# A change to a kernel

A Trainium2 kernel in Tile. Each change is traced through the code before it is run; then its result is given, and at the end why.

## The inputs

From the reference program:

~~~python
D_MODEL = 1024
BATCH = 1
SEQ = 512
DEPTH = 1
GRID_W = 64
CTX_LEN = 256
NA_HEAD_DIM = 64
N_NA_HEADS = (D_MODEL // 2) // NA_HEAD_DIM
NA_WIDTH = N_NA_HEADS * NA_HEAD_DIM
NA_WIN_H = 8
NA_WIN_W = 16
NA_QBLOCK_W = 16
NA_KSPAN_W = NA_QBLOCK_W + NA_WIN_W
ROPE_BASE = 10000.0
HG_DK = 128
HG_DV = 128
N_HG_HEADS = (D_MODEL // 2) // HG_DV
HG_KEY_WIDTH = N_HG_HEADS * HG_DK
HG_WIDTH = N_HG_HEADS * HG_DV
HG_CHUNK = 32
MIX_WIDTH = NA_WIDTH + HG_WIDTH
IN_COLS = 3 * NA_WIDTH + 3 * HG_KEY_WIDTH + 2 * HG_WIDTH
N_EXPERTS = 16
EC_CAPACITY_FACTOR = 2
D_EXPERT = ((8 * D_MODEL // 3 + 63) // 64) * 64
RMS_EPS = 1e-6
kernel_name = 'hybrid_na_hgrn2_ec_diffusion_block'
_drawn_inputs = setup_inputs
def setup_inputs(seed: int = 0) -> dict:
    key = jax.random.key(seed)
    ks = jax.random.split(key, 19)
    nrm = jax.random.normal
    d = D_MODEL
    f32 = jnp.float32
    return {
        'x': nrm(ks[0], (BATCH, SEQ, d), f32),
        'c': nrm(ks[1], (BATCH, d), f32),
        'ctx': nrm(ks[2], (BATCH, CTX_LEN, d), f32),
        'c_ctx': nrm(ks[3], (d,), f32),
        'w_mod': 0.5 * d ** -0.5 * nrm(ks[4], (DEPTH, d, 6 * d), f32),
        'b_mod': 0.01 * nrm(ks[5], (DEPTH, 6 * d), f32),
        'g_pre1': 1.0 + 0.05 * nrm(ks[6], (DEPTH, d), f32),
        'g_post1': 1.0 + 0.05 * nrm(ks[7], (DEPTH, d), f32),
        'g_pre2': 1.0 + 0.05 * nrm(ks[8], (DEPTH, d), f32),
        'g_post2': 1.0 + 0.05 * nrm(ks[9], (DEPTH, d), f32),
        'w_in': d ** -0.5 * nrm(ks[10], (DEPTH, d, IN_COLS), f32),
        'w_out': MIX_WIDTH ** -0.5 * nrm(ks[11], (DEPTH, MIX_WIDTH, d), f32),
        'na_rpb': 0.1 * nrm(ks[12], (DEPTH, N_NA_HEADS, 2 * NA_WIN_H - 1, 2 * NA_WIN_W - 1), f32),
        'hg_lb_logits': 0.5 * nrm(ks[13], (DEPTH + 1, HG_KEY_WIDTH), f32),
        'hg_norm': 1.0 + 0.05 * nrm(ks[14], (DEPTH, HG_DV), f32),
        'w_router': d ** -0.5 * nrm(ks[15], (DEPTH, d, N_EXPERTS), f32),
        'w_gate': d ** -0.5 * nrm(ks[16], (DEPTH, N_EXPERTS, d, D_EXPERT), f32),
        'w_up': d ** -0.5 * nrm(ks[17], (DEPTH, N_EXPERTS, d, D_EXPERT), f32),
        'w_down': D_EXPERT ** -0.5 * nrm(ks[18], (DEPTH, N_EXPERTS, D_EXPERT, d), f32),
    }
def setup_inputs(seed=0):
    import zlib
    import numpy as np
    out = dict(_drawn_inputs(seed))
    spreads = {}
    factors = {'g_post2': 3.807, 'na_rpb': 3.149}
    for name, (base, spread) in spreads.items():
        noise = np.random.default_rng([zlib.crc32(name.encode()), seed]).standard_normal(out[name].shape)
        drawn = base * np.exp(spread * noise) if base else spread * noise
        out[name] = jnp.asarray(drawn.astype(out[name].dtype))
    for name, factor in factors.items():
        out[name] = (out[name] * factor).astype(out[name].dtype)
    return out
~~~

## The kernel

This version passes the check below. Parts that the changes do not touch are left out, as marked.

~~~python
from contextlib import ExitStack
import numpy as np
import concourse.bass as bass
import concourse.tile as tile
from concourse import mybir
from concourse._compat import with_exitstack
F32 = mybir.dt.float32
F32R = mybir.dt.float32r
U32 = mybir.dt.uint32
I32 = mybir.dt.int32
AF = mybir.ActivationFunctionType
OP = mybir.AluOpType
PSUM = bass.MemoryType.PSUM
D = 1024
KT = D // 128
SEQ = 512
CTX = 256
NT = SEQ + CTX
GW = 64
NCB = 4
HG = 4
CH = 32
NE = 16
CAP = 64
DE = 2752
EPS = 1e-6
BIG = 1e30
COLS = {"qn": 0, "kn": 512, "vn": 1024, "qh": 1536, "zf": 2048, "zb": 2560, "ih": 3072, "gh": 3584}
C_ID = 0
C_RC = 128
C_RS = C_RC + 512
C_WIN = C_RS + 512
C_RST = C_WIN + 96
C_MF = C_RST + 512
C_MB = C_MF + 128
C_XF = C_MB + 128
C_XB = C_XF + 192
C_IOTA = C_XB + 192
NCONST = C_IOTA + 64
N_SMALL = 48
def constants():
    c = np.zeros((128, NCONST), np.float32)
    p = np.arange(128)
    c[:, C_ID:C_ID + 128] = np.eye(128, dtype=np.float32)
    t = np.arange(SEQ)
    inv = (np.float32(10000.0) ** (-np.arange(0, 32, 2, dtype=np.float32) / np.float32(32))).astype(np.float32)
    dd = p % 64
    pos = np.where((dd < 32)[:, None], (t // GW)[None, :], (t % GW)[None, :]).astype(np.float32)
    ang = (pos * inv[dd % 16][:, None]).astype(np.float32)
    c[:, C_RC:C_RC + 512] = np.cos(ang)
    sgn = np.where(dd % 32 < 16, -1.0, 1.0).astype(np.float32)
    c[:, C_RS:C_RS + 512] = np.sin(ang) * sgn[:, None]
    qq = p % 16
    for v, (j, c0) in enumerate(((0, 0), (1, 8), (3, 32))):
        q = 16 * j + qq
        w0 = np.clip(q - 8, 0, GW - 16)
        kc = c0 + np.arange(32)
        inw = (kc[None, :] >= w0[:, None]) & (kc[None, :] < w0[:, None] + 16)
        c[:, C_WIN + 32 * v:C_WIN + 32 * v + 32] = np.where(inw, 0.0, BIG)
    c[:, C_RST:C_RST + 512] = (np.arange(512) % CH != 0)[None, :]
    s = p[:, None]
    k = p[None, :]
    same = s // CH == k // CH
    c[:, C_MF:C_MF + 128] = same & (s <= k)
    c[:, C_MB:C_MB + 128] = same & (s >= k)
    sb = (p // CH)[:, None]
    f = [(i, 1) for i in (1, 2, 3)] + [(i, 2) for i in (2, 3)] + [(3, 3)]
    b = [(0, 3)] + [(i, 2) for i in (0, 1)] + [(i, 1) for i in (0, 1, 2)]
    for n, (i, dist) in enumerate(f):
        c[:, C_XF + 32 * n:C_XF + 32 * n + 32] = sb == i - dist
    for n, (i, dist) in enumerate(b):
        c[:, C_XB + 32 * n:C_XB + 32 * n + 32] = sb == i + dist
    c[:, C_IOTA:C_IOTA + 64] = np.arange(64)[None, :]
    return c
def earlier():
    p = np.arange(128)
    r, q = (p // 16)[:, None], p[:, None]
    rt, qt = (p // 16)[None, :], p[None, :]
    m = [rt <= r] * 3 + [qt < q] + [rt < r] * 3
    return np.stack(m, axis=1).astype(np.float32)
def token_order():
    p = np.arange(128)
    return np.concatenate([(p // 16) * GW + 16 * j + p % 16 for j in range(4)])
@with_exitstack
def moe_block(ctx: ExitStack, tc: tile.TileContext, I, out, dbg=None):
    nc = tc.nc
    dbg = dbg or {}
    V, S, G, T = nc.vector, nc.scalar, nc.gpsimd, nc.tensor
    def pool(name, bufs=1, side=None, space=None):
        kw = {"reuse_waits": "tile"}
        if side:
            kw["side"] = side
        if space:
            kw["space"] = space
        cm = tc.tile_pool(name=name, bufs=bufs, **kw)
        return cm, cm.__enter__()
    def close(cm):
        cm.__exit__(None, None, None)
    dram = tc.dram_tile
    NSLOT = 17
    heap_cm, heap = pool("heap", side="left")
    def big(shape, name, dt=F32):
        return heap.tile(list(shape), dt, name=name, tag="h8", bufs=NSLOT)
    ps = ctx.enter_context(tc.tile_pool(name="ps", bufs=1, space=PSUM))
    def pst(shape, tag, bufs):
        return ps.tile(list(shape), F32, name=tag, tag=tag, bufs=bufs)
    def mmt(shape=(128, 512)):
        return pst(shape, "mm", 2)
    def aux(shape=(128, 512)):
        return pst(shape, "aux", 4)
    def otl(shape=(128, 512)):
        return pst(shape, "o", 2)
    side, side2 = [], []
    def tick(n=1, of=side):
        for _ in range(n):
            while of:
                try:
                    next(of[0])
                    break
                except StopIteration:
                    of.pop(0)
    def slot(n=3):
        tick(n)
        tick(1, side2)
    def drain():
        while side2:
            tick(1, side2)
        while side:
            tick()
    cst_cm, cst = pool("cst", side="left")
    cc = cst.tile([128, NCONST], F32, name="cc")
    small = cst.tile([128, N_SMALL], F32, name="small")
    nc.sync.dma_start(small, I["small"])
    nc.sync.dma_start(cc[:, 0:128], I["consts"][:, 0:128])
    ident = cc[:, C_ID:C_ID + 128]
    pm05 = cst.tile([128, 8], F32, name="pm05")
    G.memset(pm05, -0.5)
    sc32 = cst.tile([128, KT, 32], F32, name="sc32")
    G.memset(sc32, 0.0)
    zero1 = cst.tile([128, 1], F32, name="zero1")
    G.memset(zero1, 0.0)
    zero = zero1.to_broadcast([128, 256])
    one1 = cst.tile([128, 1], F32, name="one1")
# ... lines 144 to 147 left out
    onec = cst.tile([128, 2], F32, name="onec")
    G.memset(onec, 0.0)
    G.memset(onec[0:64, 1:2], 1.0)
    thirty = cst.tile([128, 2], F32, name="thirty")
    G.memset(thirty, D ** 0.5)
    G.memset(thirty[64:128, 0:1], 1.0)
    def rnorm_of(ss0, ss1, rs):
        V.tensor_scalar(rs, ss0, ss1, D * EPS, op0=OP.add, op1=OP.add)
        G.tensor_tensor(rs, rs, pm05[:, 0:1], op=OP.pow)
    def rstd_of(ss, rs, n, of=D):
        V.tensor_scalar(rs, ss, 1.0 / of, EPS, op0=OP.mult, op1=OP.add)
        G.tensor_tensor(rs, rs, pm05[:, 0:n], op=OP.pow)
    e_cm, ep = pool("early", side="right")
    xt = []
    def load_x(i):
        if i % 2 == 0:
            load_x.two = big((128, 2, D), f"x{i}")
        x = load_x.two[:, i % 2]
        src = I["x"][i * 128:(i + 1) * 128, :] if i < 4 else I["ctx"][(i - 4) * 128:(i - 3) * 128, :]
        nc.sync.dma_start(x, src)
        xt.append(x)
# ... lines 169 to 177 left out
    def load(u):
        if u < len(ulist):
            name, half = ulist[u]
            c0 = COLS[name] + 256 * half
            raws[u] = big((128, KT, 256), "wraw")
            nc.sync.dma_start(raws[u], I["w_in"][:, c0:c0 + 256].rearrange("(k p) c -> p k c", p=128))
    def split(u):
        if u < len(ulist):
            raw = raws.pop(u)
            hi = big((128, KT, 256), "whi", F32R)
            lo = big((128, KT, 256), "wlo", F32R)
            S.activation(hi, raw, AF.Copy)
            V.tensor_sub(lo, raw, hi.bitcast(F32))
            wparts[u] = hi, lo
    def begin(u):
        split(u + 1)
        load(u + 2)
        return wparts.pop(u)
    load(0)
    sgc = cst.tile([128, 16], F32, name="sgc")
# ... lines 198 to 200 left out
    ss = cst.tile([128, 6], F32, name="ss")
    rs = cst.tile([128, 6], F32, name="rs")
    junk = ep.tile([128, D], F32, name="junk")
    def norm_x(i):
        S.activation(junk, xt[i], AF.Square, accum_out=ss[:, i:i + 1])
        rstd_of(ss[:, i:i + 1], rs[:, i:i + 1], 1)
        V.tensor_scalar(xt[i], xt[i], rs[:, i:i + 1], None, op0=OP.mult)
    def load_half(b):
        wm = []
        for k in range(KT):
            if k % 2 == 0:
                wm2 = big((128, 2, 2, 512), "wm")
            wm.append(wm2[:, k % 2])
            nc.sync.dma_start(wm[k], I["w_mod"][k * 128:(k + 1) * 128, 0:2048].rearrange(
                "p (n c) -> p n c", n=2)[:, :, 512 * b:512 * b + 512])
        return wm
    def mod_half(pm, wm, k):
        for n in range(4):
            T.matmul(pm[32 * n:32 * n + 32, :], sc32[:, k, :], wm[k][:, n // 2, (n % 2) * 256:(n % 2) * 256 + 256],
                     start=(k == 0), stop=(k == KT - 1), tile_position=(0, 32 * n))
# ... lines 221 to 227 left out
    xT = [ep.tile([128, NT], F32, name=f"xT{k}") for k in range(KT)]
    for k in range(KT):
        pl = aux()
        for i in range(4):
            T.transpose(pl[:, i * 128:(i + 1) * 128], xt[i][:, k * 128:(k + 1) * 128], ident)
        S.activation(xT[k][:, 0:512], pl, AF.Copy)
        mod_half(pms[0], wms[0], k)
    for i in range(4, 6):
        load_x(i)
    load(2)
    nc.sync.dma_start(cc[:, 128:], I["consts"][:, 128:])
    modT = cst.tile([128, 2, 16], F32, name="modT")
    hs = cst.tile([128, 2, 8], F32, name="hs")
    def mod_columns(b, pm):
        m1 = ep.tile([128, 256], F32, name=f"m1{b}")
        V.tensor_copy(m1, pm)
        pt = aux((128, 2, 2, 2, 32))
        for q in range(2):
            T.transpose(pt[:, q].rearrange("p v n s -> p (v n s)"), m1[:, q * 128:(q + 1) * 128], ident)
        for s in range(2):
            def at(a):
                return a.rearrange("p (v b n q) -> p b v q n", v=2, b=2, n=2)[:, b]
            for v in range(2):
                V.tensor_add(at(modT[:, s])[:, v], pt[:, :, v, :, s], at(small[:, 24:40])[:, v])
            k = slice(4 * b, 4 * b + 4)
            V.scalar_tensor_tensor(hs[:, s, k], modT[:, s, 8:16][:, k], 1.0, small[:, 16:24][:, k], op0=OP.add, op1=OP.mult)
    hl = [[big((128, 4, 512), f"hl{i}{g}", F32R) for g in range(2)] for i in range(2)]
    hc = [big((128, 8, 256), f"hc{i}", F32R) for i in range(2)]
    def hT(i, k, t0, t1):
        if t0 < 512:
            return hl[i][k // 4][:, k % 4, t0:t1]
        return hc[i][:, k, t0 - 512:t1 - 512]
    def modulated(s, ks, t0, t1):
        for k in ks:
            x = xT[k][:, t0:t1]
            V.tensor_scalar(x, x, hs[:, s, k:k + 1], modT[:, s, k:k + 1], op0=OP.mult, op1=OP.add)
        for k in ks:
            x = xT[k][:, t0:t1]
            S.activation(hT(0, k, t0, t1), x, AF.Copy)
            V.tensor_sub(hT(1, k, t0, t1), x, hT(0, k, t0, t1).bitcast(F32))
    gate = big((128, 4, HG, 128), "gate")
    p2 = [[mmt((128, 2, 256)) for _ in range(2)], [aux((128, 2, 256)) for _ in range(2)]]
    def w2(u):
        return wparts[u]
    def gates(u, k):
        for n, (wx, hx) in enumerate(((0, 0), (1, 0), (0, 1))):
            for t in range(4):
                T.matmul(p2[u][t // 2][:, t % 2], hT(hx, k, t * 128, t * 128 + 128), w2(u)[wx][:, k, :],
                         start=(k == 0 and n == 0 and t % 2 == 0), stop=(k == KT - 1 and n == 2),
                         skip_group_check=True)
# ... lines 278 to 310 left out
    lb = cst.tile([128, HG], F32, name="lb")
    omlb = cst.tile([128, HG], F32, name="omlb")
    lt = cst.tile([128, 4, HG], F32, name="lt")
# ... lines 314 to 321 left out
    def feat(w, f, t0, t1):
        p = mmt((128, t1 - t0))
        a = slice(f * 128, f * 128 + 128)
        n = 0
        for k in range(KT):
            for wx, hx in ((0, 0), (0, 1), (1, 0)):
                T.matmul(p, w[wx][:, k, a], hT(hx, k, t0, t1), start=(n == 0), stop=(n == 3 * KT - 1))
                n += 1
        return p
    def toks(w, t0, p):
        n = 0
        for k in range(KT):
            for wx, hx in ((0, 0), (0, 1), (1, 0)):
                T.matmul(p, hT(hx, k, t0, t0 + 128), w[wx][:, k, :], start=(n == 0), stop=(n == 3 * KT - 1))
                n += 1
# ... lines 337 to 339 left out
    def mod_rest(rows):
        for b in range(2):
            part = big((128, 2048), "part")
            for k in range(KT):
                wm = big((128, 2048), "wm")
                nc.sync.dma_start(wm, I["w_mod"][k * 128:(k + 1) * 128, 2048 * (b + 1):2048 * (b + 2)])
                for c in range(0, 2048, 512):
                    c = slice(c, c + 512)
                    if k == 0:
                        V.tensor_scalar(part[:, c], wm[:, c], sc32[:, k, 0:1], None, op0=OP.mult)
                    else:
                        V.scalar_tensor_tensor(part[:, c], wm[:, c], sc32[:, k, 0:1], part[:, c],
                                               op0=OP.mult, op1=OP.add)
# ... lines 353 to 360 left out
            nc.gpsimd.dma_start(modd[b], r[0:97:32])
    g_cm, gp = pool("hg", side="right")
    hgn = gp.tile([128, 128], F32, name="hgn")
    nc.sync.dma_start(hgn, I["hg_norm"].to_broadcast([128, 128]))
    mixh = big((128, HG, 4, 128), "mixh")
    side2.append(mod_rest(rows))
    rows = None
    def t2k(name, shape=(128, 512)):
        return gp.tile(list(shape), F32, name=name, tag="t2k", bufs=6)
    u = 2
    for half in range(2):
        for t in range(4):
            G.tensor_mul(gate[:, t, 2 * half:2 * half + 2, :], gate[:, t, 2 * half:2 * half + 2, :],
                         hgn[:, None, :].to_broadcast([128, 2, 128]))
    at = []
    for d in range(2):
        a = gp.tile([128, 4, 128], F32, name=f"at{d}")
        G.memset(a, 0.0)
        at.append(a)
    maskf = [cc[:, C_MF:C_MF + 128].bitcast(U32), cc[:, C_MB:C_MB + 128].bitcast(U32)]
    maskx = [cc[:, C_XF:C_XF + 192].bitcast(U32), cc[:, C_XB:C_XB + 192].bitcast(U32)]
    rst = cc[:, C_RST:C_RST + 512]
    def block_order(dst, src):
        return dst.rearrange("p j (r q) -> p r j q", q=16), src.rearrange("p (r j q) -> p r j q", r=8, j=4)
    def chunks(a):
        return a.rearrange("p (n c) -> p n c", c=CH)
    def hgrn_head(h, fks, q, v):
        X = {}
        for d in range(2):
            X[d] = {}
        for d in range(2):
            x, fk = X[d], fks[d]
            x["bb"] = bb = gp.tile([128, NT], F32, name="bb", bufs=2)
# ... lines 394 to 396 left out
            if d:
                bl, bc = bl[:, ::-1], bc[:, ::-1]
            V.tensor_tensor_scan(out=bl, data0=rst, data1=bl, initial=0.0, op0=OP.mult, op1=OP.add)
            V.tensor_tensor_scan(out=bc, data0=one_r, data1=bc, initial=0.0, op0=OP.mult, op1=OP.add)
        yield
        for d in range(2):
            x, bb = X[d], X[d]["bb"]
            x["ee"] = ee = t2k("ee")
            S.activation(ee, bb[:, 0:512], AF.Exp)
            x["kd"] = kd = gp.tile([128, NT], F32, name="kd", bufs=2)
            S.activation(kd[:, 0:512], bb[:, 0:512], AF.Exp, scale=-1.0)
            last = 512 if d else 767
            S.activation(kd[:, 512:768], bb[:, 512:768], AF.Exp, scale=-1.0, bias=bb[:, last:last + 1])
        yield
        for d in range(2):
            x, fk = X[d], fks[d]
            ee, kd = x["ee"], x["kd"]
            x["qx"] = qx = gp.tile([128, 4, 224], F32, name="qx", bufs=2)
# ... lines 415 to 418 left out
            e = gp.tile([128, 4, 4], F32, name="e", bufs=2)
            pre = gp.tile([128, 4, 4], F32, name="pre", bufs=2)
            suf = gp.tile([128, 4, 4], F32, name="suf", bufs=2)
            x["dt"] = dt_ = gp.tile([128, 4], F32, name="dt", bufs=2)
# ... lines 423 to 476 left out
        for d in range(2):
# ... lines 478 to 484 left out
            x["kT"] = kT = gp.tile([128, 5, 128], F32, name="kT", bufs=1)
            S.activation(kT[:, 0:3], pT, AF.Copy)
            S.activation(kT[:, 3:5], pT2, AF.Copy)
            yield
            pS = aux((128, 4, 128))
            T.matmul(pS[:, 3], kT[:, 3], v[:, 4], start=True, stop=False)
            T.matmul(pS[:, 3], kT[:, 4], v[:, 5], start=False, stop=True)
            for n, t in enumerate(order[d][:3]):
                T.matmul(pS[:, n], kT[:, n], v[:, t], start=True, stop=True)
            x["st"] = st = t2k("st", (128, 4, 128))
            V.tensor_copy(st[:, order[d][0]], pS[:, 3])
            for n in range(3):
                a, b = order[d][n], order[d][n + 1]
                V.scalar_tensor_tensor(st[:, b], st[:, a], x["dt"][:, a:a + 1], pS[:, n], op0=OP.mult, op1=OP.add)
            yield
        both = t2k("both", (128, 4, 128))
        V.tensor_add(both, at[0], at[1])
        po = otl((128, 4, 128))
        for t in range(4):
            T.matmul(po[:, t], both[:, t], v[:, t], start=(t == 0), stop=False, skip_group_check=True)
            for d in range(2):
                x = X[d]
                T.matmul(po[:, t], x["qt"][:, t * 128:(t + 1) * 128], x["st"][:, t], start=False, stop=(d == 1),
                         skip_group_check=True)
        yield
        sq = gp.tile([128, 128], F32, name="sq")
        so = gp.tile([128, 4], F32, name="so", bufs=2)
        ro = gp.tile([128, 4], F32, name="ro", bufs=2)
        for t in range(4):
            S.activation(sq, po[:, t], AF.Square, accum_out=so[:, t:t + 1])
        rstd_of(so, ro, 4, 128)
        y = t2k("y", (128, 4, 128))
        for t in range(4):
            V.scalar_tensor_tensor(y[:, t], po[:, t], ro[:, t:t + 1], gate[:, t, h], op0=OP.mult, op1=OP.mult)
        if "hg" in dbg:
            nc.sync.dma_start(dbg["hg"][:, h * 128:(h + 1) * 128].rearrange("(t p) c -> p t c", p=128), y)
        yield
        pY = aux((128, 512))
        for t in range(4):
            T.transpose(pY[:, t * 128:(t + 1) * 128], y[:, t], ident)
        dst, src = block_order(mixh[:, h], pY)
        V.tensor_copy(dst, src)
        yield
    def hgrn_pair(pr, fk, qs, vs):
        S.preload_act_table_set("natural_log_exp_and_others")
        for f in range(2):
            yield from hgrn_head(2 * pr + f, [fk[0][f], fk[1][f]], qs[f], vs[:, :, f * 128:(f + 1) * 128])
    for pr in range(2):
# ... lines 533 to 535 left out
        for f in range(2):
            q = gp.tile([128, 4, 128], F32, name="q", bufs=4)
            p = feat(w, f, 0, 512)
            S.activation(q, p.rearrange("p (t c) -> p t c", t=4), AF.Copy)
            qs.append(q)
            slot()
# ... lines 542 to 544 left out
        for t2 in range(3):
            p = mmt((128, 2, 256))
            for i in range(2):
                toks(w, (2 * t2 + i) * 128, p[:, i])
# ... lines 549 to 551 left out
        for d in range(2):
            w = begin(u)
            u += 1
            for f in range(2):
                k_ = gp.tile([128, NT], F32, name="fk", bufs=4)
                for t0, t1 in ((0, 512), (512, 768)):
                    p = feat(w, f, t0, t1)
                    S.activation(k_[:, t0:t1], p, AF.Sigmoid)
                    if t0:
                        tick(1)
                    else:
                        slot()
                h = 2 * pr + f
                V.tensor_scalar(k_, k_, omlb[:, h:h + 1], lb[:, h:h + 1], op0=OP.mult, op1=OP.add)
                fk[d].append(k_)
        side.append(hgrn_pair(pr, fk, qs, vs))
        qs = vs = fk = None
    rc = cc[:, C_RC:C_RC + 512]
    rsn = cc[:, C_RS:C_RS + 512]
    swap = [(i + 16) % 32 for i in range(32)]
    def rope(src, tile2):
        t1 = tile2("rp1")
        t2 = tile2("rp2")
        V.stream_shuffle(t2, src, mask=swap)
        V.tensor_mul(t1, src, rc)
        G.tensor_mul(t2, t2, rsn)
        return t1, t2
    krot = big((128, 4, 512), "krot")
    kvc = big((128, 2, 4, 256), "kvc")
    kctx = kvc[:, 0]
    vc = kvc[:, 1].rearrange("p a b -> p (a b)").rearrange("p (t f) -> p t f", t=2)
    for half in range(2):
        w = begin(u)
        u += 1
        for f in range(2):
            hp = 2 * half + f
            p = feat(w, f, 0, 512)
            t1, t2 = rope(p, t2k)
            G.tensor_add(krot[:, hp], t1, t2)
            slot()
            p = feat(w, f, 512, 768)
            S.activation(kctx[:, hp], p, AF.Copy)
            tick(1)
    vd = dram([8, 8, 8, 512], F32, name="vd")
# ... lines 596 to 617 left out
    bef = keep.tile([128, 7, 128], F32, name="bef")
    nc.sync.dma_start(bef, I["bef"])
    before = [bef[:, 3 - j:7 - j].rearrange("p b c -> p (b c)") for j in range(4)]
    n_cm, np_ = pool("na", side="right")
# ... lines 622 to 625 left out
    nc.sync.dma_start(vo, vblk[64:448].rearrange("(m p) f -> p m f", p=128))
    def wout(k2):
        raw = big((128, 2, D), "woraw")
        nc.sync.dma_start(raw, I["w_out"][k2 * 256:(k2 + 1) * 256, :].rearrange("(k p) c -> p k c", p=128))
        hi = big((128, 2, D), "wohi", F32R)
        lo = big((128, 2, D), "wolo", F32R)
        S.activation(hi, raw, AF.Copy)
        V.tensor_sub(lo, raw, hi.bitcast(F32))
        return hi, lo
    def outproj(p, lhs, w, n):
        m = 0
        for wx, lx in ((0, 0), (1, 0), (0, 1)):
            for k in range(4):
                T.matmul(p, lhs[lx][:, k], w[k // 2][wx][:, k % 2, n * 512:(n + 1) * 512],
                         start=(m == 0), stop=(m == 11))
                m += 1
    qpl = big((128, 4, 4, 128), "qpl")
    qrot = big((128, 4, 4, 128), "qrot")
    def n2k(name):
        return np_.tile([128, 512], F32, name=name, tag="s", bufs=5)
# ... lines 646 to 660 left out
    rpb = np_.tile([128, 8, 272], F32, name="rpb")
    nc.sync.dma_start(rpb, I["rpb"])
    wr = np_.tile([128, KT, NE], F32, name="wr")
    nc.sync.dma_start(wr, I["w_router"].rearrange("(k p) e -> p k e", p=128))
    mhi = big((128, HG, 4, 128), "mhi", F32R)
    mlo = big((128, HG, 4, 128), "mlo", F32R)
    S.activation(mhi, mixh, AF.Copy)
    V.tensor_sub(mlo, mixh, mhi.bitcast(F32))
    mixh = None
    res2 = [big((128, 2, D), f"res{i}") for i in range(2)]
    res = [res2[j // 2][:, j % 2] for j in range(4)]
    def out_state(mhi, mlo):
        wo = [wout(2), wout(3)]
        for j in range(4):
            for n in range(2):
                p = mmt()
                outproj(p, (mhi[:, :, j], mlo[:, :, j]), wo, n)
                S.activation(res[j][:, n * 512:(n + 1) * 512], p, AF.Copy)
                yield
    side.append(out_state(mhi, mlo))
    mhi = mlo = None
    affs = cst.tile([128, 4, NE], F32, name="affs")
    vt = [[ve[:, 0], ve[:, 1]], [vo[:, 0], vo[:, 1]], [vo[:, 1], vo[:, 2]], [ve[:, 2], ve[:, 3]]]
    pos = {}
    biases = [np_.tile([128, 512], F32, name=f"bias{i}") for i in range(2)]
    for b in biases:
        G.memset(b[:, 256:512], 0.0)
    def att_a(j, h):
        c0 = (0, 8, 24, 32)[j]
        off = (16, 8, 8, 0)[j]
        var = (0, 1, 1, 2)[j]
        win = cc[:, C_WIN + 32 * var:C_WIN + 32 * var + 32]
        hp, pa = h // 2, slice(64 * (h % 2), 64 * (h % 2) + 64)
        bias = biases[h % 2]
        G.tensor_sub(bias[:, 0:256].rearrange("p (b r c) -> p r b c", b=4, r=8),
                     win[:, None, :].to_broadcast([128, 8, 32]).rearrange("p r (b c) -> p r b c", c=8),
                     rpb[:, h, off:off + 256].rearrange("p (r b c) -> p r b c", r=8, b=4))
        p = aux()
        kw = krot[pa, hp].rearrange("p (r b c) -> p b r c", r=8, b=8)[:, c0 // 8:c0 // 8 + 4]
        T.matmul(p[:, 0:256], qrot[pa, hp, j], kw, start=True, stop=True)
        T.matmul(p[:, 256:512], qpl[pa, hp, j], kctx[pa, hp], start=True, stop=True)
        s = n2k("s")
        mn = np_.tile([128, 4], F32, name="mn", bufs=4)
        V.tensor_tensor_reduce(out=s, in0=p, in1=bias, op0=OP.add, op1=OP.min, scale=1.0, scalar=3e38,
                               accum_out=mn[:, 1:2])
        S.activation(s, s, AF.Exp, scale=-1.0, bias=mn[:, 1:2], accum_out=mn[:, 2:3])
        return s, mn
    def att_n(s, mn):
        V.reciprocal(mn[:, 3:4], mn[:, 2:3])
        V.tensor_scalar(s, s, mn[:, 3:4], None, op0=OP.mult)
    def att_b(s):
        pT = aux((128, 4, 128))
        for i in range(4):
            T.transpose(pT[:, i], s[:, i * 128:(i + 1) * 128], ident)
        sT = np_.tile([128, 4, 128], F32, name="sT", bufs=3)
        S.activation(sT, pT, AF.Copy)
        return sT
    def att_c(j, h, sT):
        if h == 0:
            pos[j] = otl((128, 4, 128))
        hp, pa = h // 2, slice(64 * (h % 2), 64 * (h % 2) + 64)
        for i in range(4):
            vv = vt[j][i] if i < 2 else vc[:, i - 2]
            T.matmul(pos[j][pa, hp], vv[:, h * 64:(h + 1) * 64], sT[:, i], start=(i == 0), stop=(i == 3))
    wo_na = []
    gs = [big((128, 2, D), f"gs{i}") for i in range(2)]
    g1, sh2, s2 = gs[0][:, 0], gs[0][:, 1], gs[1][:, 0]
    def gain(t, v):
        src = modd.rearrange("b (v h) c -> (b v) (h c)", v=2)[v:v + 1]
        nc.sync.dma_start(t, src.to_broadcast([128, D]))
    for t, v in ((g1, 0), (sh2, 1), (s2, 2)):
        gain(t, v)
    cr = cst.tile([128, NE], F32, name="cr")
    shT = np_.tile([128, KT, 128], F32, name="hT2", bufs=1)
    def shift_logits():
        for k4 in range(2):
            pT = aux((128, 4, 128))
            for i in range(4):
                T.transpose(pT[:, i], sh2[:, (4 * k4 + i) * 128:(4 * k4 + i + 1) * 128], ident)
            V.tensor_copy(shT[:, 4 * k4:4 * k4 + 4], pT)
        yield
        pr_ = aux((128, NE))
        for k in range(KT):
            T.matmul(pr_, shT[:, k], wr[:, k], start=(k == 0), stop=(k == KT - 1))
        V.tensor_copy(cr, pr_)
        yield
    h22 = [big((128, 2, D), f"h2{i}") for i in range(2)]
    h2 = [h22[j // 2][:, j % 2] for j in range(4)]
    def finish(j):
        po = pos.pop(j)
        nhi = np_.tile([128, 4, 128], F32R, name="nhi", bufs=1)
        nlo = np_.tile([128, 4, 128], F32R, name="nlo", bufs=1)
        S.activation(nhi, po, AF.Copy)
        V.tensor_sub(nlo, po, nhi.bitcast(F32))
        xr = np_.tile([128, D], F32, name="xr", bufs=1)
        nc.gpsimd.dma_start(xr, I["xb"][j * 128:(j + 1) * 128, :])
        if not wo_na:
            wo_na.extend([wout(0), wout(1)])
        yield
        m = np_.tile([128, D], F32, name="m", bufs=1)
        mg = np_.tile([128, D], F32, name="mg", bufs=1)
        sj = np_.tile([128, 8], F32, name="sj", bufs=2)
        junk = np_.tile([128, 512], F32, name="junk2", bufs=1)
        for n in range(2):
            c = slice(n * 512, (n + 1) * 512)
            p = mmt()
            outproj(p, (nhi, nlo), wo_na, n)
            V.tensor_add(m[:, c], p, res[j][:, c])
            S.activation(junk, m[:, c], AF.Square, accum_out=sj[:, n:n + 1])
            V.tensor_mul(mg[:, c], m[:, c], g1[:, c])
            yield
        rnorm_of(sj[:, 0:1], sj[:, 1:2], sj[:, 2:3])
        yield
        x1 = res[j]
        xs2 = h2[j]
        for n in range(2):
            c = slice(n * 512, (n + 1) * 512)
            V.scalar_tensor_tensor(x1[:, c], mg[:, c], sj[:, 2:3], xr[:, c], op0=OP.mult, op1=OP.add)
            S.activation(junk, x1[:, c], AF.Square, accum_out=sj[:, 3 + n:4 + n])
            V.tensor_mul(xs2[:, c], x1[:, c], s2[:, c])
            if n:
                rnorm_of(sj[:, 3:4], sj[:, 4:5], sj[:, 5:6])
            yield
        if "x1" in dbg:
            nc.gpsimd.dma_start(dbg["x1"][j * 128:(j + 1) * 128], x1)
        hT2 = np_.tile([128, KT, 128], F32, name="hT2", bufs=1)
        for k4 in range(2):
            pT = aux((128, 4, 128))
            for i in range(4):
                T.transpose(pT[:, i], xs2[:, (4 * k4 + i) * 128:(4 * k4 + i + 1) * 128], ident)
            S.activation(hT2[:, 4 * k4:4 * k4 + 4], pT, AF.Copy)
            yield
        pr_ = aux((128, NE))
        for k in range(KT):
            T.matmul(pr_, hT2[:, k], wr[:, k], start=(k == 0), stop=(k == KT - 1))
        sm = np_.tile([128, 4], F32, name="sm", bufs=2)
        V.scalar_tensor_tensor(affs[:, j], pr_, sj[:, 5:6], cr, op0=OP.mult, op1=OP.add)
        V.tensor_reduce(sm[:, 1:2], affs[:, j], axis=mybir.AxisListType.X, op=OP.max, negate=True)
        S.activation(affs[:, j], affs[:, j], AF.Exp, bias=sm[:, 1:2], accum_out=sm[:, 2:3])
        V.reciprocal(sm[:, 3:4], sm[:, 2:3])
        V.tensor_scalar(affs[:, j], affs[:, j], sm[:, 3:4], None, op0=OP.mult)
        yield
        for n in range(2):
            c = slice(n * 512, (n + 1) * 512)
            V.scalar_tensor_tensor(xs2[:, c], xs2[:, c], sj[:, 5:6], sh2[:, c], op0=OP.mult, op1=OP.add)
        if "h2" in dbg:
            nc.gpsimd.dma_start(dbg["h2"][j * 128:(j + 1) * 128], xs2)
    side.append(shift_logits())
    def ranks(e, row, rk, rows, c0, c1, part):
        n = c1 - c0
        for j in rows:
            a = affs[:, j, e:e + 1]
            junk = keep.tile([128, 512], F32, name="cmp", bufs=1)
            V.tensor_scalar(junk[:, 0:n], row[:, c0:c1], a, 0.0, op0=OP.is_gt, op1=OP.add,
                            accum_out=rk[:, j, part:part + 1])
            V.scalar_tensor_tensor(junk[:, 0:n], row[:, c0:c1], a, before[j][:, c0:c1], op0=OP.is_equal, op1=OP.mult,
                                   accum_out=rk[:, j, part + 1:part + 2])
    def spread(e, row, j0, j1):
        pr_ = aux((128, (j1 - j0) * 128))
        for j in range(j0, j1):
            T.transpose(pr_[:, (j - j0) * 128:(j - j0 + 1) * 128], affs[:, j, e:e + 1].to_broadcast([128, 128]), ident)
        S.activation(row[:, j0 * 128:j1 * 128], pr_, AF.Copy)
    first = {}
    def ranks_first(part):
        if part == 0:
            first["row"] = keep.tile([128, 512], F32, name="row", bufs=1)
            first["rk"] = keep.tile([128, 4, 4], F32, name="rk4")
            G.memset(first["rk"], 0.0)
            spread(0, first["row"], 0, 3)
        else:
            ranks(0, first["row"], first["rk"], range(3), 0, 384, 0)
        yield
    units = [(j, h) for j in range(4) for h in range(8)]
    A, B = {}, {}
    LB, LC = 2, 3
    for n in range(len(units) + LC):
        if n < len(units):
            A[n] = att_a(*units[n])
        if 0 <= n - 1 < len(units):
            att_n(*A[n - 1])
        if 0 <= n - LB < len(units):
            B[n - LB] = att_b(A.pop(n - LB)[0])
        if n - LC >= 0:
            j, h = units[n - LC]
            att_c(j, h, B.pop(n - LC))
            if h == 7:
                side.append(finish(j))
                if j > 1:
                    side.append(ranks_first(j - 2))
        tick()
    drain()
    if "aff" in dbg:
        nc.gpsimd.dma_start(dbg["aff"].rearrange("(t p) e -> p t e", p=128), affs)
    close(n_cm)
    g1 = sh2 = s2 = gs = None
    ctx.enter_context(tc.manual_schedule())
    m_cm, mp = pool("moe", side="right")
    acc = []
    iota = cc[:, C_IOTA:C_IOTA + CAP]
    def one_hot(hot, rk, i):
        rt = mp.tile([128, 4], F32, name="rt", bufs=2)
        V.tensor_reduce(rt, rk, axis=mybir.AxisListType.X, op=OP.add)
        V.tensor_tensor(hot[:, :, i], iota[:, None, :].to_broadcast([128, 4, CAP]),
                        rt[:, :, None].to_broadcast([128, 4, CAP]), op=OP.is_equal)
    def select(e0, out):
        hot = mp.tile([128, 4, 2, CAP], F32, name="hot", bufs=2)
        xT = mp.tile([128, KT, 2, CAP], F32, name="xT", bufs=2)
        back = mp.tile([128, 512], F32R, name="back", bufs=2)
        gt = mp.tile([128, 2], F32, name="gt", bufs=2)
        out.append((xT, back, gt))
        def gather():
            for k4 in range(2):
                pX = aux((128, 4, 2, CAP))
                for k in range(4):
                    for j in range(4):
                        T.matmul(pX[:, k], h2[j][:, (4 * k4 + k) * 128:(4 * k4 + k + 1) * 128], hot[:, j],
                                 start=(j == 0), stop=(j == 3))
                S.activation(xT[:, 4 * k4:4 * k4 + 4], pX, AF.Copy)
                yield
        def gather_one(i):
# ... lines 881 to 885 left out
            xg = keep.tile([128, 512], F32, name="cmp", bufs=1)
# ... lines 887 to 892 left out
        for i in range(2):
# ... lines 894 to 899 left out
            else:
                row = keep.tile([128, 512], F32, name="row", bufs=1)
                rk = mp.tile([128, 4, 2], F32, name="rk", bufs=2)
# ... lines 903 to 919 left out
        if e0 + 2 == NE:
            hot2 = mp.tile([128, 4, 2, CAP], F32, name="hot", bufs=2)
            for i in range(2):
                G.tensor_copy(hot2[:, :, i], hot[:, :, 1])
            back2 = mp.tile([128, 512], F32R, name="back2")
            gt2 = mp.tile([128, 1], F32, name="gt2")
# ... lines 926 to 932 left out
            for j in range(4):
                T.transpose(pT[:, j * 128:(j + 1) * 128], hot2[:, j].rearrange("p i c -> p (i c)"), ident)
            S.activation(back2, pT, AF.Copy)
    cuts = [(c, min(512, DE - c)) for c in range(0, DE, 512)]
    def expert(e, xT, y, i):
        xe = [xT[:, k, i] for k in range(KT)]
        hid = mp.tile([128, 22, CAP], F32, name="hidT", bufs=1)
        def turn(c, n, sl):
            f0 = c // 128
            pT = aux((128, 4, CAP))
            for f in range((n + 127) // 128):
                m = min(128, n - f * 128)
                T.transpose(pT[0:m, f], sl[:, f * 128:f * 128 + m], ident[0:64, 0:64])
            nf = n // 128
            V.tensor_copy(hid[:, f0:f0 + nf], pT[:, 0:nf])
            if n % 128:
                V.tensor_copy(hid[0:n % 128, f0 + nf], pT[0:n % 128, nf])
        late = None
        for c, n in cuts:
            ws = []
            for nm in ("w_gate", "w_up"):
                src = I[nm][e].rearrange("(k p) f -> p k f", p=128)
                t = []
                for k4 in range(2):
                    w = big((128, 4, 512), nm)
                    nc.sync.dma_start(w[:, :, 0:n], src[:, 4 * k4:4 * k4 + 4, c:c + n])
                    t.append(w)
                ws.append(t)
            p = mmt()
            for k in range(KT):
                for g in range(2):
                    T.matmul(p[64 * g:64 * g + 64, 0:n], xe[k], ws[g][k // 4][:, k % 4, 0:n],
                             start=(k == 0), stop=(k == KT - 1))
            if late:
                turn(*late)
            sl = mp.tile([64, 512], F32, name="sl", bufs=2)
            S.activation(sl[:, 0:n], p[0:64, 0:n], AF.Silu)
            V.tensor_mul(sl[:, 0:n], sl[:, 0:n], p[64:128, 0:n])
            late = c, n, sl
            tick()
        src = I["w_down"][e]
        if e == NE - 1:
            yield from down_last(src, hid, late, turn)
            return
        pd = otl()
        for f0 in range(0, 22, 2):
            w = big((128, 2, D), "w_down")
            if f0 < 20:
                nc.sync.dma_start(w, src[f0 * 128:f0 * 128 + 256].rearrange("(k p) c -> p k c", p=128))
            else:
                nc.sync.dma_start(w[:, 0], src[f0 * 128:f0 * 128 + 128])
                nc.sync.dma_start(w[0:64, 1], src[f0 * 128 + 128:DE])
            for f in range(2):
                m = 64 if f0 + f == 21 else 128
                for g in range(2):
                    T.matmul(pd[64 * g:64 * g + 64], hid[0:m, f0 + f], w[0:m, f, g * 512:(g + 1) * 512],
                             start=(f0 + f == 0), stop=(f0 + f == 21))
            if f0 == 4:
                turn(*late)
            if f0 % 4 == 2:
                tick()
        yield
        for g in range(2):
            S.activation(y[i * CAP:(i + 1) * CAP, g * 512:(g + 1) * 512], pd[64 * g:64 * g + 64], AF.Copy)
    def down_last(src, hid, late, turn):
        for n in range(2):
            pd = otl()
            c = slice(n * 512, n * 512 + 512)
            for f0 in range(0, 22, 4):
                w = big((128, 4, 512), "w_down")
                if f0 < 20:
                    nc.sync.dma_start(w, src[f0 * 128:f0 * 128 + 512, c].rearrange("(k p) c -> p k c", p=128))
                else:
                    nc.sync.dma_start(w[:, 0], src[f0 * 128:f0 * 128 + 128, c])
                    nc.sync.dma_start(w[0:64, 1], src[f0 * 128 + 128:DE, c])
                for f in range(f0, min(f0 + 4, 22)):
                    m, g = 64 if f == 21 else 128, f % 2
                    T.matmul(pd[64 * g:64 * g + 64], hid[0:m, f], w[0:m, f - f0], start=(f < 2), stop=(f >= 20))
                if n == 0 and f0 == 4:
                    turn(*late)
                tick()
            yield pd
    def parts(dst, src, gate_):
        S.activation(dst[0], src, AF.Copy, scale=gate_)
        V.scalar_tensor_tensor(dst[1], src, gate_, dst[0].bitcast(F32), op0=OP.mult, op1=OP.subtract)
    def add_rows(j, n, back, yn):
        p = mmt()
        for i in range(2):
            T.matmul(p, back[:, j * 128:(j + 1) * 128], yn[i], start=(i == 0), stop=(i == 1))
        return acc[j][:, n * 512:(n + 1) * 512], p
    def scatter(e0, back, gt, y, r=slice(0, 2 * CAP)):
        if not acc:
            acc2 = [big((128, 2, D), f"acc{i}") for i in range(2)]
            acc.extend(acc2[j // 2][:, j % 2] for j in range(4))
        yy = mp.tile([128, 2, 2, 512], F32R, name="yy", bufs=1)
        for n in range(2):
            for i in range(2):
                q = slice(i * CAP, (i + 1) * CAP)
                if q.stop <= r.stop:
                    parts([yy[q, 0, n], yy[q, 1, n]], y[q, n * 512:(n + 1) * 512], gt[q, i:i + 1])
        yield
        for j in range(4):
            for n in range(2):
                a, p = add_rows(j, n, back[r], [yy[r, 0, n], yy[r, 1, n]])
                if e0 == 0:
                    V.tensor_copy(a, p)
                else:
                    V.tensor_add(a, a, p)
            yield
    sel = []
    s0 = select(0, sel)
    for _ in range(2):
        next(s0)
    side.append(s0)
    for e0 in range(0, NE, 2):
        xT, back, gt = sel.pop(0)
        y = mp.tile([128, D], F32, name="y", bufs=2)
        for _ in expert(e0, xT, y, 0):
            pass
        drain()
        if e0 + 2 < NE:
            side.append(select(e0 + 2, sel))
            for _ in expert(e0 + 1, xT, y, 1):
                pass
            drain()
            side.append(scatter(e0, back, gt, y))
    side.append(scatter(NE - 2, back, gt, y, slice(0, CAP)))
    xT2, back2, gt2 = sel.pop(0)
    g2 = big((128, 2, D), "g2")[:, 0]
    gain(g2, 3)
    sums = mp.tile([128, 4, 4], F32, name="sums")
    o = big((128, 2, D), "o0"), big((128, 2, D), "o1")
    o = [o[j // 2][:, j % 2] for j in range(4)]
    yl = mp.tile([128, 2, 2, 512], F32R, name="yl")
    for n, pd in enumerate(expert(NE - 1, xT, None, 1)):
        c = slice(n * 512, (n + 1) * 512)
        if n:
            drain()
        parts([yl[:, 0, n], yl[:, 1, n]], pd, gt2)
        def total(j, n):
            a, p = add_rows(j, n, back2, [yl[:, 0, n], yl[:, 1, n]])
            V.tensor_add(a, a, p)
            S.activation(o[j][:, n * 512:(n + 1) * 512], a, AF.Square, accum_out=sums[:, j, n:n + 1])
            if n:
                rnorm_of(sums[:, j, 0:1], sums[:, j, 1:2], sums[:, j, 2:3])
            c = slice(n * 512, (n + 1) * 512)
            G.tensor_mul(a, a, g2[:, c])
        def first():
            for j in range(4):
                total(j, 0)
                yield
        if n == 0:
            side.append(first())
    def close_block(j):
        for n in range(2):
            c = slice(n * 512, (n + 1) * 512)
            V.scalar_tensor_tensor(o[j][:, c], acc[j][:, c], sums[:, j, 2:3], res[j][:, c], op0=OP.mult, op1=OP.add)
        nc.sync.dma_start(out[j * 128:(j + 1) * 128], o[j])
    for j in range(5):
        if j < 4:
# ... lines 1093 to 1121 left out
def kernel(**inputs):
# ... lines 1123 to 1126 left out
    for name, a in layout(**inputs).items():
        a = np.ascontiguousarray(a)
        arrays[f"in_{name}_dram"] = a
        aps[name] = nc.dram_tensor(f"in_{name}_dram", a.shape, mybir.dt.from_np(a.dtype), kind="ExternalInput").ap()
    out = nc.dram_tensor("out_0_dram", (SEQ, D), F32, kind="ExternalOutput").ap()
# ... lines 1132 to 1139 left out
~~~

## The check

Each version is built for the chip and then run in the instruction-level simulator with its race detector on. The run must end, and the outputs must be finite and agree with the reference within bounds. A version can fail by a data race, a semaphore race, a deadlock, NaN or inf, wrong values, a read of memory that it has not written, or a refusal by the build. The simulator fills memory that was never written with NaN and refuses most reads of bytes that still belong to an earlier tile. Tile gives a tile its slot at its first write; tiles of one tag take their slots in the order in which the code first writes them, while other ready work may be reordered; a deadlock over slots is found when the kernel is built.

## Change 1, to the kernel above

~~~diff
--- before.py
+++ after.py
@@ -27,16 +27,15 @@
 BIG = 1e30
 COLS = {"qn": 0, "kn": 512, "vn": 1024, "qh": 1536, "zf": 2048, "zb": 2560, "ih": 3072, "gh": 3584}
 C_ID = 0
-C_RC = 128
+C_IOTA = 128
+C_RC = C_IOTA + 64
 C_RS = C_RC + 512
 C_WIN = C_RS + 512
-C_RST = C_WIN + 96
-C_MF = C_RST + 512
+C_MF = C_WIN + 96
 C_MB = C_MF + 128
 C_XF = C_MB + 128
 C_XB = C_XF + 192
-C_IOTA = C_XB + 192
-NCONST = C_IOTA + 64
+NCONST = C_XB + 192
 N_SMALL = 48
 def constants():
     c = np.zeros((128, NCONST), np.float32)
@@ -57,7 +56,6 @@
         kc = c0 + np.arange(32)
         inw = (kc[None, :] >= w0[:, None]) & (kc[None, :] < w0[:, None] + 16)
         c[:, C_WIN + 32 * v:C_WIN + 32 * v + 32] = np.where(inw, 0.0, BIG)
-    c[:, C_RST:C_RST + 512] = (np.arange(512) % CH != 0)[None, :]
     s = p[:, None]
     k = p[None, :]
     same = s // CH == k // CH
@@ -97,7 +95,7 @@
     def close(cm):
         cm.__exit__(None, None, None)
     dram = tc.dram_tile
-    NSLOT = 17
+    NSLOT = 18
     heap_cm, heap = pool("heap", side="left")
     def big(shape, name, dt=F32):
         return heap.tile(list(shape), dt, name=name, tag="h8", bufs=NSLOT)
@@ -128,10 +126,10 @@
         while side:
             tick()
     cst_cm, cst = pool("cst", side="left")
-    cc = cst.tile([128, NCONST], F32, name="cc")
+    cc = cst.tile([128, C_RC], F32, name="cc")
     small = cst.tile([128, N_SMALL], F32, name="small")
     nc.sync.dma_start(small, I["small"])
-    nc.sync.dma_start(cc[:, 0:128], I["consts"][:, 0:128])
+    nc.sync.dma_start(cc, I["consts"][:, 0:C_RC])
     ident = cc[:, C_ID:C_ID + 128]
     pm05 = cst.tile([128, 8], F32, name="pm05")
     G.memset(pm05, -0.5)
@@ -235,7 +233,10 @@
     for i in range(4, 6):
         load_x(i)
     load(2)
-    nc.sync.dma_start(cc[:, 128:], I["consts"][:, 128:])
+    tab = big((128, NCONST - C_RC), "tab")
+    nc.sync.dma_start(tab, I["consts"][:, C_RC:])
+    def const(c, n):
+        return tab[:, c - C_RC:c - C_RC + n]
     modT = cst.tile([128, 2, 16], F32, name="modT")
     hs = cst.tile([128, 2, 8], F32, name="hs")
     def mod_columns(b, pm):
@@ -377,9 +378,11 @@
         a = gp.tile([128, 4, 128], F32, name=f"at{d}")
         G.memset(a, 0.0)
         at.append(a)
-    maskf = [cc[:, C_MF:C_MF + 128].bitcast(U32), cc[:, C_MB:C_MB + 128].bitcast(U32)]
-    maskx = [cc[:, C_XF:C_XF + 192].bitcast(U32), cc[:, C_XB:C_XB + 192].bitcast(U32)]
-    rst = cc[:, C_RST:C_RST + 512]
+    maskf = [const(C_MF, 128).bitcast(U32), const(C_MB, 128).bitcast(U32)]
+    maskx = [const(C_XF, 192).bitcast(U32), const(C_XB, 192).bitcast(U32)]
+    rst = gp.tile([128, 512], F32, name="rst")
+    G.memset(rst, 1.0)
+    G.memset(rst[:, 0:512:CH], 0.0)
     def block_order(dst, src):
         return dst.rearrange("p j (r q) -> p r j q", q=16), src.rearrange("p (r j q) -> p r j q", r=8, j=4)
     def chunks(a):
@@ -507,13 +510,12 @@
                 T.matmul(po[:, t], x["qt"][:, t * 128:(t + 1) * 128], x["st"][:, t], start=False, stop=(d == 1),
                          skip_group_check=True)
         yield
-        sq = gp.tile([128, 128], F32, name="sq")
+        y = t2k("y", (128, 4, 128))
         so = gp.tile([128, 4], F32, name="so", bufs=2)
         ro = gp.tile([128, 4], F32, name="ro", bufs=2)
         for t in range(4):
-            S.activation(sq, po[:, t], AF.Square, accum_out=so[:, t:t + 1])
+            S.activation(y[:, t], po[:, t], AF.Square, accum_out=so[:, t:t + 1])
         rstd_of(so, ro, 4, 128)
-        y = t2k("y", (128, 4, 128))
         for t in range(4):
             V.scalar_tensor_tensor(y[:, t], po[:, t], ro[:, t:t + 1], gate[:, t, h], op0=OP.mult, op1=OP.mult)
         if "hg" in dbg:
@@ -566,8 +568,8 @@
                 fk[d].append(k_)
         side.append(hgrn_pair(pr, fk, qs, vs))
         qs = vs = fk = None
-    rc = cc[:, C_RC:C_RC + 512]
-    rsn = cc[:, C_RS:C_RS + 512]
+    rc = const(C_RC, 512)
+    rsn = const(C_RS, 512)
     swap = [(i + 16) % 32 for i in range(32)]
     def rope(src, tile2):
         t1 = tile2("rp1")
@@ -689,7 +691,7 @@
         c0 = (0, 8, 24, 32)[j]
         off = (16, 8, 8, 0)[j]
         var = (0, 1, 1, 2)[j]
-        win = cc[:, C_WIN + 32 * var:C_WIN + 32 * var + 32]
+        win = const(C_WIN + 32 * var, 32)
         hp, pa = h // 2, slice(64 * (h % 2), 64 * (h % 2) + 64)
         bias = biases[h % 2]
         G.tensor_sub(bias[:, 0:256].rearrange("p (b r c) -> p r b c", b=4, r=8),
@@ -746,12 +748,25 @@
         yield
     h22 = [big((128, 2, D), f"h2{i}") for i in range(2)]
     h2 = [h22[j // 2][:, j % 2] for j in range(4)]
+    early = {}
+    def project(j, hp):
+        if hp == 0:
+            if not wo_na:
+                wo_na.extend([wout(0), wout(1)])
+            early[j] = ([np_.tile([128, 4, 128], F32R, name=nm, bufs=1) for nm in ("nhi", "nlo")], [mmt(), mmt()])
+        (nhi, nlo), p = early[j]
+        S.activation(nhi[:, hp], pos[j][:, hp], AF.Copy)
+        V.tensor_sub(nlo[:, hp], pos[j][:, hp], nhi[:, hp].bitcast(F32))
+        for n in range(2):
+            for m, (wx, a) in enumerate(((0, nhi), (1, nhi), (0, nlo))):
+                T.matmul(p[n], a[:, hp], wo_na[hp // 2][wx][:, hp % 2, n * 512:(n + 1) * 512],
+                         start=(hp == 0 and m == 0), stop=(hp == 3 and m == 2))
     def finish(j):
-        po = pos.pop(j)
-        nhi = np_.tile([128, 4, 128], F32R, name="nhi", bufs=1)
-        nlo = np_.tile([128, 4, 128], F32R, name="nlo", bufs=1)
-        S.activation(nhi, po, AF.Copy)
-        V.tensor_sub(nlo, po, nhi.bitcast(F32))
+        if j not in early:
+            nhi = np_.tile([128, 4, 128], F32R, name="nhi", bufs=1)
+            nlo = np_.tile([128, 4, 128], F32R, name="nlo", bufs=1)
+            S.activation(nhi, pos[j], AF.Copy)
+            V.tensor_sub(nlo, pos[j], nhi.bitcast(F32))
         xr = np_.tile([128, D], F32, name="xr", bufs=1)
         nc.gpsimd.dma_start(xr, I["xb"][j * 128:(j + 1) * 128, :])
         if not wo_na:
@@ -763,8 +778,11 @@
         junk = np_.tile([128, 512], F32, name="junk2", bufs=1)
         for n in range(2):
             c = slice(n * 512, (n + 1) * 512)
-            p = mmt()
-            outproj(p, (nhi, nlo), wo_na, n)
+            if j in early:
+                p = early[j][1][n]
+            else:
+                p = mmt()
+                outproj(p, (nhi, nlo), wo_na, n)
             V.tensor_add(m[:, c], p, res[j][:, c])
             S.activation(junk, m[:, c], AF.Square, accum_out=sj[:, n:n + 1])
             V.tensor_mul(mg[:, c], m[:, c], g1[:, c])
@@ -832,7 +850,7 @@
         yield
     units = [(j, h) for j in range(4) for h in range(8)]
     A, B = {}, {}
-    LB, LC = 2, 3
+    LB, LC = 3, 4
     for n in range(len(units) + LC):
         if n < len(units):
             A[n] = att_a(*units[n])
@@ -843,6 +861,9 @@
         if n - LC >= 0:
             j, h = units[n - LC]
             att_c(j, h, B.pop(n - LC))
+            if j in [3] and h in (5, 7):
+                for hp in range(0 if h == 5 else h // 2, h // 2 + 1):
+                    project(j, hp)
             if h == 7:
                 side.append(finish(j))
                 if j > 1:
@@ -852,6 +873,7 @@
     if "aff" in dbg:
         nc.gpsimd.dma_start(dbg["aff"].rearrange("(t p) e -> p t e", p=128), affs)
     close(n_cm)
+    tab = None
     g1 = sh2 = s2 = gs = None
     ctx.enter_context(tc.manual_schedule())
     m_cm, mp = pool("moe", side="right")
@@ -954,7 +976,10 @@
                 src = I[nm][e].rearrange("(k p) f -> p k f", p=128)
                 t = []
                 for k4 in range(2):
-                    w = big((128, 4, 512), nm)
+                    if (c, nm, k4) in ((1536, "w_up", 0), (1536, "w_up", 1), (2048, "w_gate", 0)):
+                        w = mp.tile([128, 4, 512], F32, name="wx", bufs=3)
+                    else:
+                        w = big((128, 4, 512), nm)
                     nc.sync.dma_start(w[:, :, 0:n], src[:, 4 * k4:4 * k4 + 4, c:c + n])
                     t.append(w)
                 ws.append(t)
@@ -1024,7 +1049,7 @@
         if not acc:
             acc2 = [big((128, 2, D), f"acc{i}") for i in range(2)]
             acc.extend(acc2[j // 2][:, j % 2] for j in range(4))
-        yy = mp.tile([128, 2, 2, 512], F32R, name="yy", bufs=1)
+        yy = big((128, 2, 2, 512), "yy", F32R)
         for n in range(2):
             for i in range(2):
                 q = slice(i * CAP, (i + 1) * CAP)
@@ -1046,7 +1071,7 @@
     side.append(s0)
     for e0 in range(0, NE, 2):
         xT, back, gt = sel.pop(0)
-        y = mp.tile([128, D], F32, name="y", bufs=2)
+        y = big((128, D), "y")
         for _ in expert(e0, xT, y, 0):
             pass
         drain()
@@ -1063,7 +1088,7 @@
     sums = mp.tile([128, 4, 4], F32, name="sums")
     o = big((128, 2, D), "o0"), big((128, 2, D), "o1")
     o = [o[j // 2][:, j % 2] for j in range(4)]
-    yl = mp.tile([128, 2, 2, 512], F32R, name="yl")
+    yl = big((128, 2, 2, 512), "yl", F32R)
     for n, pd in enumerate(expert(NE - 1, xT, None, 1)):
         c = slice(n * 512, (n + 1) * 512)
         if n:
~~~

### Trace

1. Hunks in order.
- Constants: `C_IOTA`=128, `C_RC`=192, `C_RST` removed; `cc` shrinks to 192 columns.
- `NSLOT` 17→18 (tag h8).
- New h8 tile `tab`, helper `const`; `maskf`, `maskx`, `rc`, `rsn`, `win` read `tab`.
- `rst` becomes a `gp` tile built by two GpSimd memsets.
- `sq` removed; Square writes `y` (tag t2k).
- New `project`: `nhi`/`nlo` per `hp`, two mm tiles, reads of `pos[3]`; `finish` uses `early`.
- `LB, LC` = 3, 4; `project` called at j=3, h=5 and 7.
- `tab = None`; tag wx (bufs=3) in `mp`; `yy`, `y`, `yl` move to h8.

2. Offsets. C_RS=704, C_WIN=1216, C_MF=1312, C_MB=1440, C_XF=1568, C_XB=1760, NCONST=1952. `tab` has 1760 columns, 7040 B, under the 8192 B slot. `const(C_XB,192)` is 1568:1760, ending exactly at the edge. `iota = cc[:,128:192]` is filled by `dma_start(cc, consts[:, 0:C_RC])`. The `tab` DMA is traced before every `const` read.

3. Space. Left side: heap +8192 B, `cc` from 2464·4=9856 B to 768 B, so −9088 B; net −896 B. Pool hg: `rst` +2048, `sq` −512, with the left side +640 B overall. Pool moe: wx +24576, `yy` −8192, `y` −8192 (2×4096), `yl` −8192, net 0. The hg total cannot be formed because tiles are left out; 640 B is a small open risk. Up to the end of attention, `tab` takes the added slot, so 17 remain for the rest.

4. `rst`. `G.memset(rst,1.0)` then `G.memset(rst[:,0:512:CH],0.0)` gives zeros at 0, 32, …, 480, equal to `arange%CH != 0`. Both are declared writes to one tile, and the scan reads after both.

5. `y` in t2k (bufs=6). Does the earlier first write starve the tag? Per head: ee, ee, st, st, both, y, plus `rp1`/`rp2` from rope and any tiles in left-out lines. The request keeps its place in the tag's order: `y` was requested and written in this same segment before the change. When Square writes `y`, the readers of st and both (the `po` matmuls) are already traced. The Square junk is overwritten by `scalar_tensor_tensor(y[:, t], po[:, t], ro…)`, which depends on `ro`, hence on all four Squares. Values are unchanged.

6. Tag s (bufs=5) with LB=3. At iteration n, `att_a(n)` writes s(n) while s(n−1), s(n−2), s(n−3) live; `att_b(n−3)` frees the last. Four live out of five. `sT` (bufs=3): written at n, read by `att_c` at n+1, two live.

7. Tag mn (bufs=4). Last readers of mn(k) are `att_n` at k+1. `A` holds `(s, mn)` until `A.pop(n−3)`, so four tiles are referenced when mn(n) is written: n, n−1, n−2, n−3. Four fits bufs=4 exactly, and releases depend on accessors only.

8. Which `hp` does `project` see? h=5: `range(0, 3)` gives hp 0, 1, 2, whose heads 0–5 are written by `att_c`. h=7: `range(3, 4)` gives hp 3, heads 6, 7 written. All four appear once. `start` falls on hp 0, m 0 of each `p[n]`, each a full bank of its own; `stop` on hp 3, m 2. The products (whi,nhi), (wlo,nhi), (whi,nlo) match `outproj`, and `wo_na[hp//2][wx][:, hp%2]` matches `w[k//2][wx][:, k%2]`.

9. `pos[3]` bank. ScalarE and VectorE read hp 0–2, then `att_c` h=6, 7 writes hp 3 with `start=(i==0)`. The Trainium skill, PSUM — Partial Sum Buffer, says such a start clears bits, not data, so finished heads keep their values. It warns that two engines on one bank collide; Tile serialises same-bank pairs of different engines within one tile, which covers these reads and writes. Dropping `pos.pop` keeps `pos[0]` referenced until… `pos` is never cleared: with tag o at bufs=2, `pos[2]` needs the slot of `pos[0]`. Its last accessor is `V.tensor_sub(nlo, pos[j], …)` in finish(0), and the release hangs on accessors. The code's `x = None` assignments hint that reference lifetime might matter; this is set aside as builder behaviour that is not shown.

10. mm slots: does finish(2) still hold or need one when project takes both? Unit index k=8j+h runs `att_c` at n=k+4. One tick per iteration; an exhausted generator is popped and the next advanced in the same tick.
- `side` starts with out_state (8 segments) and shift_logits (2); leftovers from earlier phases depend on lines 596–660, left out. Assuming none: ticks 0–9, tick 10 empty.
- finish segments: load (1), two outproj (2, 3), rnorm (4), two x1 (5, 6), two hT2 (7, 8), router (9), tail run without a yield in the tick that starts the next generator.
- finish(0) appended at n=11: ticks 11–19 run segments 1–9. finish(1) appended at 19: tick 20 runs the tail of finish(0) and segment 1, ticks 20–28. finish(2) appended at 27: segment 1 at tick 29, the two `mmt()` at ticks 30 and 31.
- project at unit 29, n=33. finish(2)'s mm tiles are read at 30 and 31, so both slots are free. Tick 33 is segment 5. Slack is one to two ticks of leftover delay.

11. mm held from n=33 until finish(3) segments 2, 3. In between: finish(2) segments 5–9 and tail, `ranks_first(0)`, `att_*`; these use aux and o only. finish(3) takes `early[j][1][n]`, no new `mmt()`. No request for mm stands in that window.

12. `nhi`/`nlo` (bufs=1). finish(2)'s pair is last read by outproj at tick 31; project's first write comes at 33. In finish(3) the names are unbound, but the `j in early` branch never touches them. `wo_na` was filled at tick 11. F32R outputs from ScalarE and VectorE with one PSUM input are legal.

13. MoE. wx: per expert three tiles (cut 1536 up halves, cut 2048 gate half 0), each read by its cut's matmuls before the next expert's; n=512 for both cuts, fully written. In h8, long-lived: res 2, h2 2, acc 2, `y` up to 2, `yy` 1, later g2, o 2, `yl`: at most about 13 of 18, leaving four for a cut. `y` rows 0:64 and 64:128 are written by experts e0 and e0+1; the last `y` has rows 0:64 written and `scatter(…, slice(0, CAP))` reads only q=0:64. `yl` is written by `parts` before `add_rows`. Deciding lines in select and gather_one are left out.

14. Weighing. No certain fault appears. Possible ones, by order met: hg space (+640 B), and a slot deadlock on mm or `nhi` if leftover side work pushed finish(2) back by two or more ticks. The riskiest new access is project holding both mm banks and rewriting `nhi` at n=33; it is closed by finish(2)'s outproj falling at ticks 30–31 and by `p = early[j][1][n]` in finish(3). The forecast is a pass.

Verdict before the run: it passes the check (chance of passing: 72 in 100).

### Result

The version passed the check.

## Why change 1 passed

A near version deadlocked:

~~~text
DeadlockException: Deadlock detected!
Tile xr_4292 (needed by I-4293, InstDMACopy from kernel.py::771) is waiting for a slot of tag 'xr' (without tag= or offset=, a tile's tag is its name) of pool 'na' (bufs=1); all of that tag's slots are held by xr_4079.
Tile nhi_4143 (needed by I-4147, InstActivation from kernel.py::758) is waiting for a slot of tag 'nhi' (without tag= or offset=, a tile's tag is its name) of pool 'na' (bufs=1); all of that tag's slots are held by nhi_4075.
[cut]
~~~

From that version to this one:

~~~diff
--- before.py
+++ after.py
@@ -851,5 +851,5 @@
     units = [(j, h) for j in range(4) for h in range(8)]
     A, B = {}, {}
-    LB, LC = 2, 3
+    LB, LC = 3, 4
     for n in range(len(units) + LC):
         if n < len(units):
@@ -862,6 +862,6 @@
             j, h = units[n - LC]
             att_c(j, h, B.pop(n - LC))
-            if j in [3] and h in (3, 5, 7):
-                for hp in range(0 if h == 3 else h // 2, h // 2 + 1):
+            if j in [3] and h in (5, 7):
+                for hp in range(0 if h == 5 else h // 2, h // 2 + 1):
                     project(j, hp)
             if h == 7:
@@ -977,6 +977,6 @@
                 t = []
                 for k4 in range(2):
-                    if (c, nm, k4) == (1536, "w_up", 0):
-                        w = mp.tile([128, 4, 512], F32, name="wx", bufs=1)
+                    if (c, nm, k4) in ((1536, "w_up", 0), (1536, "w_up", 1), (2048, "w_gate", 0)):
+                        w = mp.tile([128, 4, 512], F32, name="wx", bufs=3)
                     else:
                         w = big((128, 4, 512), nm)
@@ -1050,5 +1050,5 @@
             acc2 = [big((128, 2, D), f"acc{i}") for i in range(2)]
             acc.extend(acc2[j // 2][:, j % 2] for j in range(4))
-        yy = mp.tile([128, 2, 2, 512], F32R, name="yy", bufs=1)
+        yy = big((128, 2, 2, 512), "yy", F32R)
         for n in range(2):
             for i in range(2):
@@ -1072,5 +1072,5 @@
     for e0 in range(0, NE, 2):
         xT, back, gt = sel.pop(0)
-        y = mp.tile([128, D], F32, name="y", bufs=2)
+        y = big((128, D), "y")
         for _ in expert(e0, xT, y, 0):
             pass
~~~

The tight spot is `project(3, 0)`. It takes the one `nhi`/`nlo` slot (`bufs=1`) and both mm slots from the main loop while finish(2) advances on `side` one segment per `tick()`. The deciding rule comes from the check as stated and from the code: a tile gets its slot at its first write, and tiles of one tag are first written in code order.

With `h in (5, 7)` and `LC = 4`, `project` is traced at n=33. By then finish(2) has traced its `mmt()`, `outproj` and `V.tensor_add(m[:, c], p, …)` at ticks 30 and 31. Its `nhi` and mm tiles can therefore be released.

In the near version (`h in (3, 5, 7)`, `LC = 3`), `project` comes at n=27+3=30. With `LC = 3`, finish(0) starts at tick 10, so on the same count finish(2) has run its first two segments (ticks 28 and 29): `nhi_4075` is written and its first `outproj` is traced, but the second `outproj` that reads it is still untraced. `nhi_4143` waits for that slot, as the message says.

The message is cut. The cycle likely closes through mm: project's `[mmt(), mmt()]` stand ahead of finish(2)'s second `mmt()` in the tag, and their matmuls need the new `nhi`. The `xr` wait likely follows, since `xr_4079` is last read after finish(2)'s outproj.

On this count the start at `h == 5` is what protects the passing version, since `LC = 4` moves `project` and finish(2) later by the same one tick. `h == 3` with `LC = 4` (n=31) and `h == 5` with `LC = 3` (n=32) are not run.

On a chip. No chip run of this version is shown, and a pass in the simulator leaves that open.

The trace in hindsight. Step 10 decided it: project at n=33, finish(2)'s `mmt()` at ticks 30 and 31. Its "Slack is one to two ticks" is loose: finish(2) can slip by one tick, since tick 32 still precedes n=33, and idle tick 10 absorbs one more leftover tick, so harm needs three leftover ticks, which push finish(2) back by the two that step 14 names. Step 13 is false in "leaving four": its own list sums to 2+2+2+2+1+1+2+1=13, so at least five of 18 remain. Steps 3, 5, 10 and 13 rested on left-out lines; step 9 set aside the dropped `pos.pop`. The pass settles hg space, leftover side work and `pos` release for the build and simulator only.

To carry over. When work that takes a `bufs=1` tag or all slots of a PSUM tag is pulled forward into a loop that interleaves generators by `tick()`, count the ticks and confirm that the previous holder's last readers and its own slot requests are traced before the new first write.
